# A change to a kernel

A Trainium2 kernel in raw Bass. Each change is traced through the code before it is run; then its result is given, and at the end why.

## The inputs

From the reference program:

~~~python
D_MODEL = 1024
BATCH = 1
SEQ = 256
DEPTH = 2
EPS = 1e-6
D_FF = -(-8 * D_MODEL // (3 * 256)) * 256
POOL_WINDOWS = (2, 4, 8, 16)
POOL_WIDTH = D_MODEL // 2
POOL_GROUP = POOL_WIDTH // len(POOL_WINDOWS)
HGRN_HEADS = 4
HGRN_DK = 128
HGRN_DV = (D_MODEL // 2) // HGRN_HEADS
HGRN_CHUNK = 64
HGRN_KW = HGRN_HEADS * HGRN_DK
HGRN_VW = HGRN_HEADS * HGRN_DV
HYB_IN = POOL_WIDTH + 2 * HGRN_KW + 2 * HGRN_VW
HYB_OUT = POOL_WIDTH + HGRN_VW
DIL_GROUPS = ((128, 1), (512, 4), (2048, 16))
ATT_HEADS_PER_GROUP = 8
ATT_HEAD_DIM = 64
ATT_GROUP_WIDTH = ATT_HEADS_PER_GROUP * ATT_HEAD_DIM
N_ATT_HEADS = len(DIL_GROUPS) * ATT_HEADS_PER_GROUP
ATT_QKV = 3 * len(DIL_GROUPS) * ATT_GROUP_WIDTH
ATT_OUT = ATT_GROUP_WIDTH
REL_BUCKETS = 32
REL_MAX_DIST = 2048
N_HYB = (DEPTH + 1) // 2
N_ATT = DEPTH // 2
HEAD_DIM = 128
BLOCK = 128
GRID_W = 64
NEG_INF = -1e30
RET_HEADS = D_MODEL // 256
RET_DK = 128
RET_DV = 256
RET_CHUNK = 128
RET_THETA = 10000.0
SWA_KV_HEADS = 2
def setup_inputs(seed=0):
    out = dict(first_inputs(seed))
    for name, value in second_inputs(seed + 1).items():
        if name != "x":
            out[name + "_2"] = value
    return out
def setup_inputs(seed=0):
    import zlib
    import numpy as np
    out = dict(_drawn_inputs(seed))
    spreads = {}
    factors = {'ret_norm_2': 4.264,
     'swa_q_norm_2': 8.0,
     'swa_k_norm_2': 8.0,
     'swa_sink_2': 8.0,
     'ax_q_norm_2': 8.0,
     'ax_k_norm_2': 8.0}
    for name, (base, spread) in spreads.items():
        noise = np.random.default_rng([zlib.crc32(name.encode()), seed]).standard_normal(out[name].shape)
        drawn = base * np.exp(spread * noise) if base else spread * noise
        out[name] = __import__('jax').numpy.asarray(drawn.astype(out[name].dtype))
    for name, factor in factors.items():
        out[name] = (out[name] * factor).astype(out[name].dtype)
    return out
~~~

## The kernel

This version passes the check below. Parts that the changes do not touch are left out, as marked.

~~~python
from contextlib import ExitStack
import concourse.bass as bass
from concourse import mybir
F32 = mybir.dt.float32
F32R = mybir.dt.float32r
ALU = mybir.AluOpType
ACT = mybir.ActivationFunctionType
AX = mybir.AxisListType.X
P = 128
S = 256
D = 1024
KD = D // P
# ... lines 13 to 27 left out
PHASES = [("hyb_in", 10), ("hyb_out", 4), ("ffn0", 3 * NG1), ("qkv", 18), ("att_out", 2), ("ffn1", 3 * NG1),
          ("even_in", 18), ("even_out", 8), ("mlp0", 2 * NG2), ("odd_in", 6), ("odd_out", 4), ("mlp1", 2 * NG2)]
# ... lines 30 to 37 left out
BLOCK0 = {"hyb_in": 0, "qkv": 5, "even_in": 14, "odd_in": 23}
Y_DONE = [2 * FIRST[_name] for _name in ("ffn0", "qkv", "ffn1", "even_in", "mlp0", "odd_in", "mlp1")] + [HALVES]
COLS, _n = {}, 0
for _name, _k in [("c", 8), ("g_pre", 32), ("b_shift", 32), ("b_scale", 32), ("g_two", 32), ("pool_scale", 4),
                  ("lb", 4), ("hgrn_norm", 1), ("ret_norm", 8), ("swa_q", 1), ("swa_k", 1), ("ax_q", 1), ("ax_k", 1)]:
    COLS[_name] = _n
    _n += _k
NCOLS = _n
# ... lines 46 to 49 left out
proj_free
gate_ready hid_ready hhid_hi hhid_lo
mrelu mhid mhid_hi mhid_lo
band_in lb_step lb_act pool_d pool_dc pool_y pool_yc
# ... lines 54 to 63 stand in the diff
    with ExitStack() as ctx:
        s = {name: ctx.enter_context(nc.semaphore(name)) for name in SEMS}
        raw_in = [s[f"raw_in{i}"] for i in range(RAW)]
        ada_in = [s["ada_in0"], s["ada_in1"]]
        bias_in = [s["bias_in0"], s["bias_in1"], s["bias_in2"]]
        def sb(stack, name, shape, dt=F32):
            return stack.enter_context(nc.sbuf_tensor(name, shape, dt))
        ps = ctx.enter_context(nc.psum_tensor("ps", [P, 8, 512], F32))
# ... lines 72 to 79 left out
        cols = sb(ctx, "cols", [P, NCOLS])
# ... lines 81 to 87 left out
        with ExitStack() as first:
# ... lines 89 to 92 left out
            with ExitStack() as r:
                xn1 = sb(r, "xn1", [P, 2, D])
                h321 = sb(r, "h321", [P, 2, 512])
                vtab = sb(r, "vtab", [33, 24 + 8])
# ... lines 97 to 136 left out
        with ExitStack() as r:
            f3 = sb(r, "f3", [P, 26, S])
            tok3 = sb(r, "tok3", [P, 2, 1280])
            sq3 = sb(r, "sq3", [P, 2, 512])
            rs3 = sb(r, "rs3", [P, 2, 512])
# ... lines 142 to 148 stand in the diff
            prob3 = sb(r, "prob3", [P, 3, 512])
            pt3 = sb(r, "pt3", [P, 2, 512])
            yhi3 = sb(r, "yhi3", [P, 8, S], F32R)
# ... lines 152 to 156 left out
        def col(name, i=0, n=1):
            return cols[:, COLS[name] + i:COLS[name] + i + n]
# ... lines 159 to 164 left out
        def bcast(ap, n):
            return ap.unsqueeze(1).to_broadcast([ap.shape[0], n, ap.shape[1]])
        def row_of(ap, n):
# ... lines 168 to 174 stand in the diff
            if b < 14:
                return 2 * (b % 3)
            return 4 + 2 * ((b - (14 if b < 23 else 23)) % 2)
# ... lines 178 to 196 left out
        def splits_after(j, k):
            if j == 0:
                return [(k + 1) // 2] if k in (1, 3, 5) else []
            at = (3, 7) if j % 2 == 0 else (7, 7)
            return [next_halves(j)[i] for i in range(2) if at[i] == k]
# ... lines 202 to 259 left out
        def _(sp):
# ... lines 261 to 312 left out
            proj(FIRST["even_in"], t["w_in_even_2"][0], EVEN)
# ... lines 314 to 316 left out
            load(FIRST["odd_in"], 0, src_up(t["w_in_odd_2"][0], ODD_K))
            proj(FIRST["odd_in"] + 1, t["w_in_odd_2"][0], ODD_Q)
            load(FIRST["odd_in"] + 5, 0, src_up(t["w_in_odd_2"][0], ODD_V))
# ... lines 320 to 322 left out
            for i in range(4):
                tt, c = i // 2, slice((i % 2) * 512, (i % 2 + 1) * 512)
# ... lines 325 to 328 left out
        def _(pool):
# ... lines 330 to 369 left out
                              [[1, P], [DH * VLEN_DIL, DG], [1, S]])
                pool.dma_start(dbias[:, h % 2, :, :], src).then_inc(DL_BIAS[h % 2], 16)
# ... lines 372 to 378 stand in the diff
                if h >= 3:
                    pool.wait_ge(s["sw_z"], 2 * (h - 2))
                src = bass.AP(t["vec_swa"].tensor, t["vec_swa"].offset + h * VLEN_SWA, [[1, P], [1, 3 * P]])
# ... lines 382 to 388 stand in the diff
            def split(H, it=0):
                if isinstance(it, int) and H >= HALVES:
# ... lines 391 to 397 left out
            def evac(b, done, kind, dst, f, tok, it=0, per=0):
                act.wait_ge(s["pe_used"], done + 12 * it)
                pair = pair_of(b)
                if kind == "B":
                    out = f[:, bass.ds(dst + per * it, 4), :].rearrange("p a (i t) -> p a i t", i=2)
                    A.copy(out, unpaired(flat(pair), 4)).then_inc(s["proj_free"], 1)
                elif kind == "A":
                    A.copy(tok[:, :, dst:dst + 512].rearrange("p a (i t) -> p a i t", i=2),
                           unpaired(flat(pair), 2)).then_inc(s["proj_free"], 1)
                else:
                    A.copy(f[:, dst[0]:dst[0] + 2, :].rearrange("p a (i t) -> p a i t", i=2),
                           unpaired(ps[:, pair, :], 2))
                    A.copy(tok[:, :, dst[1]:dst[1] + 256].rearrange("p a (i t) -> p a i t", i=2),
                           unpaired(ps[:, pair + 1, :], 2)) \
                        .then_inc(s["proj_free"], 1)
            def proj(name, blocks, f, tok, at=0, it=0, per=0, last=None):
                for b, (kind, _, dst) in enumerate(blocks):
                    for q in range(4):
                        if b == last and q == 3:
                            evac(BLOCK0[name] + at + b, 2 * FIRST[name] + 4 * (at + b + 1), kind, dst, f, tok, it, per)
                        split(2 * (FIRST[name] + 2 * (at + b)) + 4 + q, it)
                    if b != last:
                        evac(BLOCK0[name] + at + b, 2 * FIRST[name] + 4 * (at + b + 1), kind, dst, f, tok, it, per)
# ... lines 421 to 432 left out
            def square_y(p, i):
                c = slice((i % 2) * 512, (i % 2 + 1) * 512)
# ... lines 435 to 437 left out
            def square_x(j, i):
                c = slice((i % 2) * 512, (i % 2 + 1) * 512)
# ... lines 440 to 442 left out
            def root(dst, half, total, sem_mean, n, sem_root):
                act.wait_ge(s[sem_mean], n)
                small_n[0] += 1
                A.activation(dst, half, ACT.Ln, bias=total, scale=1.0 / D).then_inc(s["act_step"], 1)
# ... lines 447 to 542 left out
            act.dma_start(cols[:, :], t["cols"]).then_inc(s["cols_in"], 16)
            act.dma_start(ident[:, :], t["ident"]).then_inc(s["const_in"], 16)
            act.dma_start(vtab[:, :], t["vtab"]).then_inc(s["const_in"], 16)
# ... lines 546 to 575 left out
            for b in range(3):
                proj("hyb_in", HYB[b:b + 1], f1, tok1, b)
                if b == 1:
                    act.wait_ge(s["proj_free"], 2)
# ... lines 580 to 595 left out
            act.wait_ge(s["proj_free"], 3)
# ... lines 597 to 635 left out
            act.wait_ge(s["proj_free"], 5)
# ... lines 637 to 705 left out
            f3l = f3[:, :, :].rearrange("p a b -> p (a b)")
# ... lines 707 to 711 left out
            def sw_square(i):
                act.wait_ge(s["proj_free"], 15 + (i + 1) // 2)
                if i >= 2:
                    act.wait_ge(s["nr_ssq"], i - 1)
                A.activation(sq3[:, i % 2, :], f3l[:, SWA_CHUNKS[i]:SWA_CHUNKS[i] + 512], ACT.Square) \
                    .then_inc(s["nr_sq"], 1)
            def sw_root(i):
                act.wait_ge(s["nr_ssq"], i + 1)
                if i >= 2:
                    act.wait_ge(s["nr_done"], i - 1)
                rsqrt(rs3[:, i % 2, :], ps[:, SWA_SSQ_BANK[i], :], 1.0 / P, s["nr_ln"], i + 1, s["nr_r"])
            def sw_khi(i):
                act.wait_ge(s["nr_done"], i + 1)
                A.copy(qkhi[:, i, :], f3l[:, SWA_CHUNKS[i]:SWA_CHUNKS[i] + 512]).then_inc(s["qkv_hi"], 1)
            def sw_exp(h):
                act.wait_ge(s["sw_z"], 2 * h + 2)
                for u in range(2):
                    p = prob3[:, h % 3, u * S:(u + 1) * S]
                    A.activation(p, p, ACT.Exp, scale=-1.0, bias=small[:, 0, 2 * h + u:2 * h + u + 1],
                                 accum_out=small[:, 1, 2 * h + u:2 * h + u + 1]).then_inc(s["sw_e"], 1)
                A.activation(small[:, 3, 2 * h:2 * h + 2], small[:, 0, 2 * h:2 * h + 2], ACT.Exp,
                             bias=sinkt[:, h:h + 1]).then_inc(s["sw_sink"], 1)
            def sw_copy(h):
                act.wait_ge(s["sw_t"], h + 1)
                if h >= 2:
                    act.wait_ge(s["sw_o"], h - 1)
                A.copy(pt3[:, h % 2, :], ps[:, 2, :]).then_inc(s["sw_tc"], 1)
            def sw_yhi(i):
                act.wait_ge(s["sw_o"], 2 * i + 2)
# ... lines 741 to 754 left out
            def ret_hi(h):
                act.wait_ge(s["rt_g"], h + 1)
                A.copy(hhi[:, 2 * h:2 * h + 2, :].rearrange("p a b -> p (a b)"),
                       f3l[:, 2048 + 512 * h:2560 + 512 * h]).then_inc(s["rt_hi"], 1)
# ... lines 759 to 860 left out
            act.wait_ge(s["proj_free"], 23)
# ... lines 862 to 881 left out
            def ax_square(i):
                act.wait_ge(s["proj_free"], 24 + (i + 1) // 2)
                if i >= 2:
                    act.wait_ge(s["ax_ssq"], i - 1)
                A.activation(sq3[:, i % 2, :], f3l[:, AX_CHUNKS[i]:AX_CHUNKS[i] + 512], ACT.Square) \
                    .then_inc(s["ax_sq"], 1)
            def ax_root(i):
                act.wait_ge(s["ax_ssq"], i + 1)
                if i >= 2:
                    act.wait_ge(s["ax_done"], i - 1)
                rsqrt(rs3[:, i % 2, :], ps[:, AX_SSQ_BANK[i], :], 1.0 / P, s["ax_ln"], i + 1, s["ax_r"])
            def ax_hi(i):
                act.wait_ge(s["ax_roped"], i + 1)
                A.copy(qkhi[:, i, :], f3l[:, AX_CHUNKS[i]:AX_CHUNKS[i] + 512]).then_inc(s["ax_khi"], 1)
            def ax_exp(h):
                act.wait_ge(s["ax_z"], h + 1)
                if h >= 3:
                    act.wait_ge(s["ax_t"], h - 2)
                for u in range(2):
                    A.activation(prob3[:, h % 3, u * S:(u + 1) * S], ps[:, h % 2, u * S:(u + 1) * S], ACT.Exp,
                                 bias=small[:, 0, 2 * h + u:2 * h + u + 1],
                                 accum_out=small[:, 1, 2 * h + u:2 * h + u + 1]).then_inc(s["ax_e"], 1)
            def ax_copy(h):
                act.wait_ge(s["ax_t"], h + 1)
                if h >= 2:
                    act.wait_ge(s["ax_o"], h - 1)
                A.copy(pt4[:, h % 2, :], ps[:, 2, :]).then_inc(s["ax_tc"], 1)
            def ax_yhi(i):
                act.wait_ge(s["ax_o"], 2 * i + 2)
                A.copy(y3[i], ps[:, 3, :]).then_inc(s["ax_hi"], 1)
# ... lines 912 to 914 left out
            A.copy(f3[:, 8:10, :].rearrange("p a (i t) -> p a i t", i=2), unpaired(ps[:, 4, :], 2)) \
                .then_inc(s["proj_free"], 1)
# ... lines 917 to 944 left out
            A.copy(tok3[:, :, 0:256].rearrange("p a (i t) -> p a i t", i=2), unpaired(ps[:, 7, :], 2)) \
                .then_inc(s["proj_free"], 1)
            act.wait_ge(s["ax_ssq"], 5)
            act.wait_ge(s["ax_done"], 3)
            A.activation(rs3[:, 0, :], ps[:, AX_SSQ_BANK[4], :], ACT.Ln, bias=eps[:, 0:1], scale=1.0 / P) \
                .then_inc(s["ax_ln"], 1)
# ... lines 951 to 953 left out
            act.wait_ge(s["ax_ln"], 5)
            A.activation(rs3[:, 0, :], rs3[:, 0, :], ACT.Exp, scale=-0.5).then_inc(s["ax_r"], 1)
# ... lines 956 to 981 left out
        def _(dve):
            V = nc.vector
            steps = [0]
            def link(ins):
                steps[0] += 1
                ins.then_inc(s["dve_step"], 1)
                dve.wait_ge(s["dve_step"], steps[0])
# ... lines 989 to 995 left out
            def ada_item(acc, b, n, k, it=0):
# ... lines 997 to 1002 left out
                else:
                    dve.wait_ge(s["ada_step"], 8 * b + k + 16 * it)
                    ins = V.scalar_tensor_tensor(out=out, in0=ada_ring[:, kh, kk, :], scalar=sc[:, k:k + 1],
# ... lines 1006 to 1010 left out
            def ada_first(a):
                dve.wait_ge(raw_in[a % RAW], 16 * (a // RAW + 1))
                mine = [kk for kk in range(4) if kk not in ada_direct(a)]
                for kk in mine:
# ... lines 1015 to 1018 left out
                    else:
                        ins = V.scalar_tensor_tensor(out=out, in0=w, scalar=sc[:, k:k + 1], in1=out, op0=ALU.mult,
# ... lines 1021 to 1036 left out
            def gate_add(j, bank):
                dve.wait_ge(s["gates_sum"], j + 1)
                dve.wait_ge(s[f"wrow_in{j % 2}"], 16 * (j // 2 + 1))
                V.tensor_tensor(gg[:, j % 2, :], flat(bank), gg[:, j % 2, :], ALU.add).then_inc(s["gate_added"], 1)
            def gate_gain(j):
                dve.wait_ge(s["gate_added"], j + 1)
                dve.wait_ge(s["grow_in"], 16 * (j + 1))
                V.tensor_tensor(gg[:, j % 2, :], gg[:, j % 2, :], grow[:, :], ALU.mult).then_inc(s["gates_ready"], 1)
# ... lines 1045 to 1050 left out
            def mean_y(p, tt):
                dve.wait_ge(s["ssq_y"], 4 * p + 2 * tt + 1)
                V.tensor_scalar(small[:, 5, 5 + tt:6 + tt], stat[:, 2 * tt:2 * tt + 1], 1.0 / D, EPS, ALU.mult,
                                ALU.add).then_inc(s["mean_y"], 1)
            def mean_x(j, tt):
                dve.wait_ge(s["ssq_x"], 4 * j + 2 * tt + 1)
                V.tensor_scalar(small[:, 5, 7 + tt:8 + tt], stat[:, 4 + 2 * tt:5 + 2 * tt], 1.0 / D, EPS, ALU.mult,
                                ALU.add).then_inc(s["mean_x"], 1)
# ... lines 1059 to 1065 left out
            def update_x(p, tt):
                dve.wait_ge(s["root_y"], 2 * p + tt + 1)
                dve.wait_ge(s["y_gated"], 4 * p + 2 * tt + 2)
                for i in (2 * tt, 2 * tt + 1):
                    V.scalar_tensor_tensor(out=x[:, tt, cols_of(i)], in0=xn_of(p)[1][:, i % 2, :],
                                           scalar=r_y[:, tt:tt + 1], in1=x[:, tt, cols_of(i)], op0=ALU.mult,
                                           op1=ALU.add).then_inc(s["x_ready"], 1)
# ... lines 1073 to 1106 left out
            def pre(j):
                def shifted(k):
# ... lines 1109 to 1111 left out
                    V.tensor_scalar(h32_slot(j, k), turned_ps(j, k), scol[:, j, k:k + 1], shcol[:, j, k:k + 1],
                                    ALU.mult, ALU.add).then_inc(s["h32_ready"], 1)
                if j < 4:
                    shifted(1)
                for k in range(KD):
# ... lines 1117 to 1123 left out
                    else:
                        dve.wait_ge(s["hhi_ready"], 8 * j + bank_last(j, k) + 1)
                        V.scalar_tensor_tensor(out=lo, in0=turned_ps(j, k), scalar=scol[:, j, k:k + 1], in1=hi,
                                               op0=ALU.mult, op1=ALU.subtract).then_inc(s["hlo_ready"], 1)
# ... lines 1128 to 1192 left out
            link(V.tensor_scalar(col("ax_q"), col("ax_q"), HEAD_SCALE, None, ALU.mult))
# ... lines 1194 to 1211 left out
            V.tensor_scalar(lbt[:, 4:8], lbt[:, 0:4], -1.0, 1.0, ALU.mult, ALU.add).then_inc(s["lb_done"], 1)
# ... lines 1213 to 1224 left out
            V.tensor_tensor(QG, fl[:, 0:1024], fl[:, 1024:2048], ALU.mult).then_inc(s["hg_prep"], 1)
# ... lines 1226 to 1235 left out
            def level(lv):
# ... lines 1237 to 1248 left out
                V.tensor_tensor(tot[1][:, 0:nb], t3[:, :, 0], t3[:, :, 1], ALU.mult).then_inc(s["hg_step"], 1)
# ... lines 1250 to 1269 left out
            for c in range(2):
# ... lines 1271 to 1275 left out
                V.tensor_tensor(yv, yv, fl[:, 2048 + 512 * c:2560 + 512 * c], ALU.mult).then_inc(s["hg_fin"], 1)
# ... lines 1277 to 1321 left out
            def dl_norm(p):
                dve.wait_ge(s["dl_o"], p + 1)
                V.tensor_tensor(yd, ps[:, 2, 0:S], pt2[:, 18 * P:20 * P], ALU.mult).then_inc(s["dl_y"], 1)
# ... lines 1325 to 1356 left out
            f3l = f3[:, :, :].rearrange("p a b -> p (a b)")
            f3rl = f3r[:, :, :].rearrange("p a b -> p (a b)")
            HE, HX = 2 * FIRST["even_in"], 2 * FIRST["even_out"]
            def next_split(b, q):
                split(HE + 4 * b + 4 + q)
            def sw_norm(i):
                dve.wait_ge(s["nr_r"], i + 1)
                f = f3l[:, SWA_CHUNKS[i]:SWA_CHUNKS[i] + 512]
                V.scalar_tensor_tensor(out=f, in0=f, scalar=col("swa_q" if i else "swa_k"), in1=rs3[:, i % 2, :],
                                       op0=ALU.mult, op1=ALU.mult).then_inc(s["nr_done"], 1)
            def sw_klo(i):
                dve.wait_ge(s["qkv_hi"], i + 1)
                c = slice(SWA_CHUNKS[i], SWA_CHUNKS[i] + 512)
                V.tensor_tensor(f3rl[:, c], f3l[:, c], qkhi[:, i, :].bitcast(F32), ALU.subtract) \
                    .then_inc(s["qkv_lo"], 1)
            def sw_scores(h):
# ... lines 1373 to 1377 left out
                for u in range(2):
                    win = bass.AP(full.tensor, full.offset + 3 * P - 1 - u * P, [list(full.ap[0]), [-1, S]])
                    V.tensor_tensor_reduce(out=prob3[:, h % 3, u * S:(u + 1) * S], in0=ps[:, h % 2, u * S:(u + 1) * S],
                                           in1=win, scale=-1.0, scalar=nsink[:, h:h + 1], op0=ALU.add, op1=ALU.min,
                                           accum_out=small[:, 0, 2 * h + u:2 * h + u + 1]).then_inc(s["sw_z"], 1)
            def sw_divide(h):
                l = small[:, 1, 2 * h:2 * h + 2]
                dve.wait_ge(s["sw_e"], 2 * h + 2)
                dve.wait_ge(s["sw_sink"], h + 1)
                link(V.tensor_tensor(l, l, small[:, 3, 2 * h:2 * h + 2], ALU.add))
                link(V.reciprocal(small[:, 4, 2 * h:2 * h + 2], l))
                for u in range(2):
                    p = prob3[:, h % 3, u * S:(u + 1) * S]
                    ins = V.tensor_scalar(p, p, small[:, 4, 2 * h + u:2 * h + u + 1], None, ALU.mult)
                ins.then_inc(s["sw_pn"], 1)
            def sw_ylo(i):
                dve.wait_ge(s["sw_hi"], i + 1)
                V.tensor_tensor(ylo3[:, 2 * i:2 * i + 2, :].rearrange("p a b -> p (a b)"), ps[:, 3, :],
                                yhi3[:, 2 * i:2 * i + 2, :].rearrange("p a b -> p (a b)").bitcast(F32),
                                ALU.subtract).then_inc(s["sw_lo"], 1)
            def decay_of(h):
                dve.wait_ge(s["dec_step"], 3)
                V.tensor_scalar(decay[:, h, :], dist[:, 0, :], lgam[:, 0, h:h + 1], None, ALU.mult) \
                    .then_inc(s["dec_step"], 1)
                dve.wait_ge(s["dec_step"], 4 + 2 * h)
# ... lines 1403 to 1417 stand in the diff
                dve.wait_ge(s["sw_t"], 8)
                if h >= 2:
                    dve.wait_ge(s["rt_o"], h - 1)
                V.scalar_tensor_tensor(out=prob3[:, h % 2, :], in0=ps[:, h % 2, :], scalar=HEAD_SCALE,
                                       in1=decay[:, h, :], op0=ALU.mult, op1=ALU.mult).then_inc(s["rt_p"], 1)
            def ret_norm(h):
                dve.wait_ge(s["rt_r"], h + 1)
                for c in range(2):
                    V.scalar_tensor_tensor(out=f3l[:, 4096 + 512 * h + c * S:4096 + 512 * h + (c + 1) * S],
                                           in0=ps[:, 2, c * S:(c + 1) * S],
                                           scalar=col("ret_norm", 2 * h + c),
                                           in1=rs3[:, h % 2, 0:S], op0=ALU.mult, op1=ALU.mult).then_inc(s["rt_y"], 1)
            def ret_gate(h):
                dve.wait_ge(s["rt_sig"], h + 1)
                dve.wait_ge(s["rt_y"], 2 * h + 2)
                g = f3l[:, 2048 + 512 * h:2560 + 512 * h]
                V.tensor_tensor(g, g, f3l[:, 4096 + 512 * h:4608 + 512 * h], ALU.mult).then_inc(s["rt_g"], 1)
            def ret_lo(h):
                dve.wait_ge(s["rt_hi"], h + 1)
                V.tensor_tensor(hlo[:, 2 * h:2 * h + 2, :].rearrange("p a b -> p (a b)"),
                                f3l[:, 2048 + 512 * h:2560 + 512 * h],
                                hhi[:, 2 * h:2 * h + 2, :].rearrange("p a b -> p (a b)").bitcast(F32),
# ... lines 1440 to 1446 stand in the diff
            next_split(0, 2)
            next_split(0, 3)
# ... lines 1449 to 1553 left out
            def ax_norm(i):
                dve.wait_ge(s["ax_r"], i + 1)
                f = f3l[:, AX_CHUNKS[i]:AX_CHUNKS[i] + 512]
                V.scalar_tensor_tensor(out=f, in0=f, scalar=col("ax_q" if i else "ax_k"), in1=rs3[:, i % 2, :],
                                       op0=ALU.mult, op1=ALU.mult).then_inc(s["ax_done"], 1)
# ... lines 1559 to 1569 stand in the diff
                V.tensor_tensor(f3rl[:, c], f3l[:, c], qkhi[:, i, :].bitcast(F32), ALU.subtract) \
                    .then_inc(s["ax_klo"], 1)
            def ax_max(h):
                dve.wait_ge(s["ax_s"], h + 1)
                V.tensor_reduce(small[:, 0, 2 * h:2 * h + 2], ps[:, h % 2, :].rearrange("p (u s) -> p u s", u=2), AX,
                                ALU.max, negate=True).then_inc(s["ax_z"], 1)
            def ax_divide(h):
                dve.wait_ge(s["ax_e"], 2 * h + 2)
                link(V.reciprocal(small[:, 4, 2 * h:2 * h + 2], small[:, 1, 2 * h:2 * h + 2]))
                for u in range(2):
                    p = prob3[:, h % 3, u * S:(u + 1) * S]
                    ins = V.tensor_scalar(p, p, small[:, 4, 2 * h + u:2 * h + u + 1], None, ALU.mult)
                ins.then_inc(s["ax_pn"], 1)
            def ax_ylo(i):
                dve.wait_ge(s["ax_hi"], i + 1)
                V.tensor_tensor(hlo[:, 2 * i:2 * i + 2, :].rearrange("p a b -> p (a b)"), ps[:, 3, :],
                                hhi[:, 2 * i:2 * i + 2, :].rearrange("p a b -> p (a b)").bitcast(F32),
                                ALU.subtract).then_inc(s["ax_lo"], 1)
# ... lines 1588 to 1594 stand in the diff
            split(H0 + 8)
            ax_klo(0)
            split(H0 + 9)
# ... lines 1598 to 1602 left out
            ax_klo(1)
            ax_rope(2)
            ax_max(0)
            ax_klo(2)
# ... lines 1607 to 1618 left out
            ax_klo(3)
# ... lines 1620 to 1627 left out
            ax_klo(4)
# ... lines 1629 to 1647 left out
        def _(pe):
            def mm(out, lhsT, rhs, first=True, last=True):
                return pe.matmul(out, lhsT, rhs, start=first, stop=last, skip_group_check=True)
            def three(out, stat_hi, stat_lo, mov_hi, mov_lo, first, last):
                mm(out, stat_hi, mov_hi, first, False)
                mm(out, stat_hi, mov_lo, False, False)
# ... lines 1654 to 1659 left out
            def half(H, it, k):
# ... lines 1661 to 1664 left out
            def proj(name, blocks, at=0, it=0, j=None):
                for i, (kind, _, _) in enumerate(blocks):
# ... lines 1667 to 1669 left out
                    if b >= 3:
                        pe.wait_ge(s["proj_free"], free_for(b) + 3 * it)
# ... lines 1672 to 1830 left out
            mm(ps[0:8, 7, :], vtab[:, 24:32], voh[:, 3 * VLEN_DIL:]).then_inc(s["vec_dil"], 1)
# ... lines 1832 to 1846 left out
            pe.wait_ge(s["proj_free"], 1)
# ... lines 1848 to 1855 left out
            def level_scores(lv):
# ... lines 1857 to 1864 left out
                if lv == NM - 1:
                    pe.wait_ge(s["proj_free"], 4)
# ... lines 1867 to 1875 left out
            for i in range(8):
                b = 3 + i // 4
                if i % 4 == 0:
                    pe.wait_ge(s["proj_free"], b - 2)
# ... lines 1880 to 1887 left out
            pe.wait_ge(s["proj_free"], 5)
# ... lines 1889 to 1932 left out
            pe.wait_ge(s["proj_free"], 12)
# ... lines 1934 to 1950 left out
            def dl_turn(p, i):
                n = 5 * p + i
                pe.wait_ge(s["dl_e"], 4 * p + (2 if i < 2 else 4))
                if n < 2:
                    pe.wait_ge(s["proj_free"], 14 if n else 10)
# ... lines 1956 to 1992 left out
            pe.wait_ge(s["proj_free"], 11)
            for q in range(4):
                proj_half("A", pair_of(13), HV + q, q)
                if q == 1:
                    pe.wait_ge(s["proj_free"], 13)
# ... lines 1998 to 2024 left out
            f3l = f3[:, :, :].rearrange("p a b -> p (a b)")
            HE, HX = 2 * FIRST["even_in"], 2 * FIRST["even_out"]
            def even_half(b, q):
                if q == 0:
                    pe.wait_ge(s["proj_free"], free_for(14 + b))
                proj_half(EVEN[b][0], pair_of(14 + b), HE + 4 * b + q, q)
            def sw_sums(i):
                pe.wait_ge(s["nr_sq"], i + 1)
                if i >= 3:
                    pe.wait_ge(s["sw_tc"], i - 2)
                if i == 4:
                    pe.wait_ge(s["nr_r"], 4)
                mm(ps[:, SWA_SSQ_BANK[i], :], ones[:, :], sq3[:, i % 2, :]).then_inc(s["nr_ssq"], 1)
            def sw_scores(h):
# ... lines 2039 to 2041 left out
                else:
                    pe.wait_ge(s["nr_r"], 2 + h)
                kh = qkhi[:, 0, (h // 4) * S:(h // 4 + 1) * S]
                qh = qkhi[:, 1 + h // 2, (h % 2) * S:(h % 2 + 1) * S]
                for u in range(2):
                    q = slice((1 - u) * P, (2 - u) * P)
# ... lines 2048 to 2050 left out
            def sw_turn(h):
                pe.wait_ge(s["sw_pn"], h + 1)
                if h:
                    pe.wait_ge(s["sw_tc"], h)
                    pe.wait_ge(s["nr_r"], min(h, 2) + 3)
# ... lines 2056 to 2060 left out
            def sw_values(h):
                pe.wait_ge(s["sw_tc"], h + 1)
                if h and h % 2 == 0:
                    pe.wait_ge(s["sw_lo"], h // 2)
                a = 1024 + (h // 4) * P
                for st in range(2):
# ... lines 2067 to 2081 stand in the diff
                    pe.wait_ge(s["rt_p"], h - 1)
                for i in range(2):
                    m = mm(ps[:, h % 2, i * S:(i + 1) * S], f3[:, 4 + h, i * P:(i + 1) * P], f3[:, h, :])
                m.then_inc(s["rt_s"], 1)
            def ret_out(h):
# ... lines 2087 to 2089 left out
                for c in range(2):
                    for i in range(2):
                        m = mm(ps[:, 2, c * S:(c + 1) * S], tok3[:, i, h * S + c * P:h * S + (c + 1) * P],
                               prob3[:, h % 2, i * S:(i + 1) * S], i == 0, i == 1)
                m.then_inc(s["rt_o"], 1)
            def ret_sums(h):
# ... lines 2096 to 2098 left out
                for c in range(2):
                    m = mm(ps[:, 3, 0:S], ones[:, :], sq3[:, h % 2, c * S:(c + 1) * S], c == 0, c == 1)
                m.then_inc(s["rt_ssq"], 1)
            def even_out(e):
                hi, lo = (yhi3, ylo3) if e < 8 else (hhi, hlo)
                c = e % 8 // 2
                pe.wait_ge(s["sw_lo" if e < 8 else "rt_lo"], c + 1)
                if e == 0:
                    pe.wait_ge(s["proj_free"], 23)
                down_half(HX + e, 0, hi[:, 2 * c:2 * c + 2, :], lo[:, 2 * c:2 * c + 2, :], e % 2, e == 0)
            proj("even_in", EVEN[0:1], 0, j=4)
# ... lines 2110 to 2156 left out
            even_half(6, 1)
            sw_values(6)
            even_half(6, 2)
# ... lines 2160 to 2170 stand in the diff
            ret_scores(0)
            even_half(8, 0)
            ret_scores(1)
# ... lines 2174 to 2196 left out
            mlp(FIRST["mlp0"], 0, 5, 4)
            turn(6, 6)
            HI, HO = 2 * FIRST["odd_in"], 2 * FIRST["odd_out"]
# ... lines 2200 to 2217 stand in the diff
                    q = slice((1 - u) * P, (2 - u) * P)
                    m = three(ps[:, h % 2, u * S:(u + 1) * S], qh[:, q], f3r[:, h, q],
                              kh, f3r[:, 8 + h // 4, :], u == 0, u == 1)
                m.then_inc(s["ax_s"], 1)
            def ax_turn(h):
# ... lines 2223 to 2230 stand in the diff
                                         prob3[:, h % 3, u * S + st * P:u * S + (st + 1) * P], ident[:, :])
# ... lines 2232 to 2240 stand in the diff
                    m = mm(ps[:, 3, (h % 2) * S:(h % 2 + 1) * S], tok3[:, st, a:a + P],
                           pt4[:, h % 2, st * S:(st + 1) * S], st == 0, st == 1)
                m.then_inc(s["ax_o"], 1)
            def ax_out(i, tokens=(0, 1), last=True):
                pe.wait_ge(s["ax_lo"], i // 2 + 1)
# ... lines 2246 to 2248 left out
            def value_part(h, parts):
                wh, wl = half(HI + 10 + h, 0, 4)
                for kk in parts:
                    k = 4 * h + kk
                    for tt in range(2):
                        ts = slice(tt * P, (tt + 1) * P)
# ... lines 2255 to 2258 left out
            up(HI, 0, 4, 6)
            pe.wait_ge(s["proj_free"], free_for(24))
            proj_half("B", 6, HI + 2, 0)
# ... lines 2262 to 2280 stand in the diff
            ax_scores(1)
            proj_half("B", 4, HI + 9, 3, parts=(1,))
            pe.wait_ge(s["proj_free"], 25)
# ... lines 2284 to 2290 left out
            value_part(1, (2, 3))
            ax_sums(4)
            ax_turn(2)
# ... lines 2294 to 2306 stand in the diff
            ax_turn(4)
            ax_out(2)
# ... lines 2309 to 2321 left out
            pe.wait_ge(s["ax_lo"], 4)
# ... lines 2323 to 2325 left out
def constants():
    import numpy as np
    f = np.float32
    s_, t_ = np.arange(S)[:, None], np.arange(S)[None, :]
    out = {"ident": np.eye(P, dtype=f)}
    band = np.zeros((P, 2, 4, S), f)
    for g, win in enumerate((2, 4, 8, 16)):
        m = ((s_ <= t_) & (s_ > t_ - win)) / np.minimum(t_ + 1, win) - (s_ == t_)
        band[:, :, g, :] = m.astype(f).reshape(2, P, S).transpose(1, 0, 2)
    out["band"] = band.reshape(P, 2048)
    a, b = np.arange(P)[:, None], np.arange(P)[None, :]
    masks = [a == b] + [(a // (2 * m) == b // (2 * m)) & (a // m % 2 == 0) & (b // m % 2 == 1)
                        for m in (1, 2, 4, 8, 16, 32, 64)]
    out["masks"] = np.stack(masks, 1).astype(f)
    voh = np.zeros((33, 3 * VLEN_DIL + VLEN_SWA), f)
    voh[32] = NEG
    rel = 127 - np.arange(VLEN_DIL)
    dist = -rel
    df = np.maximum(dist, 1).astype(f)
    large = 16 + (np.log(df / f(16)) / f(np.log(2048 / 16)) * f(16)).astype(np.int32)
    bucket = np.where(dist < 16, dist, np.minimum(large, 31))
    for g, (win, dil) in enumerate(((128, 1), (512, 4), (2048, 16))):
        ok = (dist >= 0) & (dist % dil == 0) & (dist // dil <= win // dil) & (dist < S)
        i = np.nonzero(ok)[0]
        voh[bucket[i], g * VLEN_DIL + i] = 1
        voh[32, g * VLEN_DIL + i] = 0
    rel = 255 - np.arange(VLEN_SWA)
    n = np.abs(rel)
    nf = np.maximum(n, 1).astype(f)
    large = 8 + (np.log(nf / f(8)) / f(np.log(128 / 8)) * f(8)).astype(np.int32)
    bucket = np.where(rel > 0, 16, 0) + np.where(n < 8, n, np.minimum(large, 15))
    i = np.nonzero(n <= 128)[0]
# ... lines 2358 to 2360 left out
    d = (t_ - s_).astype(f).reshape(2, P, S).transpose(1, 0, 2)
    out["dist"] = np.stack([np.maximum(d, 0), np.maximum(-d, 0)], 1).reshape(P, 2, 512)
# ... lines 2363 to 2384 stand in the diff
    b = np.asarray(v["ada_b"]).reshape(4, 3, D)
    parts = {
        "c": c(v["c"]), "g_pre": c(v["norm_pre"]), "b_shift": c(b[:, 0]), "b_scale": c(b[:, 1]),
# ... lines 2388 to 2399 stand in the diff
def kernel(**inputs):
    import numpy as np
# ... lines 2402 to 2404 left out
    arrays = {name: np.ascontiguousarray(inputs[name]) for name in DIRECT}
# ... lines 2406 to 2408 left out
    for name, a in arrays.items():
        t[name] = nc.dram_tensor(f"in_{name}", a.shape, mybir.dt.from_np(a.dtype), kind="ExternalInput").ap()
# ... lines 2411 to 2416 left out
~~~

## The check

Each version is built for the chip and then run in the instruction-level simulator with its race detector on. The run must end, and the outputs must be finite and agree with the reference within bounds. A version can fail by a data race, a semaphore race, a deadlock, NaN or inf, wrong values, a read of memory that it has not written, or a refusal by the build. The simulator fills memory that was never written with NaN and refuses most reads of bytes that still belong to an earlier tile.

## Change 1, to the kernel above

~~~diff
--- before.py
+++ after.py
@@ -54,10 +54,10 @@
 sig_ready hg_prep hg_scores hg_masked hg_merged hg_step hg_copied hg_o hg_sq hg_ssq hg_r hg_ln hg_fin hyb_hi hyb_lo
 vec_dil vec_dil_c vec_out vec_swa
 bias_in0 bias_in1 bias_in2 dl_bias0 dl_bias1 dl_s0 dl_s dl_z dl_e dl_t dl_tc dl_td dl_o dl_r dl_y dl_yhi dl_ylo gate_added
-even_in nr_sq nr_ssq nr_ln nr_r nr_done rp_rot rp_done
+even_in nr_sq nr_ssq nr_ln nr_r nr_done rp_done
 dec_step dec_ready rt_sig rt_g rt_s rt_p rt_o rt_sq rt_ssq rt_ln rt_r rt_y rt_hi rt_lo
 sw_s sw_z sw_e sw_pn sw_t sw_tc sw_tl sw_o qkv_hi qkv_lo sw_sink sw_hi sw_lo
-ax_sq ax_ssq ax_ln ax_r ax_done ax_rot ax_roped ax_khi ax_klo ax_s ax_z ax_e ax_pn ax_t ax_tc ax_o ax_hi ax_lo
+ax_sq ax_ssq ax_ln ax_r ax_done ax_roped ax_khi ax_klo ax_s ax_z ax_e ax_pn ax_t ax_tc ax_o ax_hi ax_lo
 out_done dve_step act_step one_ready
 """.split()
 def program(nc, t):
@@ -142,7 +142,6 @@
             dist = sb(r, "dist", [P, 2, 512])
             decay = sb(r, "decay", [P, HL, 512])
             rope = sb(r, "rope", [P, 2, S])
-            rotm = sb(r, "rotm", [P, P])
             lgam = sb(r, "lgam", [P, 4, 8])
             sinkt = sb(r, "sinkt", [P, 8])
             sbias = sb(r, "sbias", [P, 3, 3 * P])
@@ -168,7 +167,7 @@
             return bass.AP(ap.tensor, ap.offset, [[0, P], [1, n]])
         SWA_CHUNKS = [24 * S] + [16 * S + 512 * i for i in range(4)]
         AX_CHUNKS = [8 * S] + [512 * i for i in range(4)]
-        AX_SSQ_BANK, AX_ROT_BANK = (0, 0, 1, 6, 4), (1, 2, 3, 0, 1)
+        AX_SSQ_BANK = (0, 0, 1, 6, 4)
         def pair_of(b):
             if b in (12, 13):
                 return (6, 1)[b - 12]
@@ -372,7 +371,6 @@
             pool.wait_ge(s["hlo_ready"], 8 * 5)
             pool.dma_start(dist[:, :, :], t["dist"]).then_inc(s["even_in"], 16)
             pool.dma_start(rope[:, :, :], t["rope_ret"]).then_inc(s["even_in"], 16)
-            pool.dma_start(rotm[:, :], t["rot_ret"]).then_inc(s["even_in"], 16)
             pool.dma_start(lgam[:, 0, :], row_of(t["ret_decay_logit_2"], 8)).then_inc(s["even_in"], 16)
             pool.dma_start(sinkt[:, :], row_of(t["swa_sink_2"], 8)).then_inc(s["even_in"], 16)
             for h in range(8):
@@ -382,7 +380,6 @@
                 pool.dma_start(sbias[:, h % 3, :], src).then_inc(bias_in[h % 3], 16)
             pool.wait_ge(s["hlo_ready"], 8 * 7)
             pool.dma_start(rope[:, :, :], t["rope_ax"]).then_inc(s["even_in"], 16)
-            pool.dma_start(rotm[:, :], t["rot_ax"]).then_inc(s["even_in"], 16)
         @block.scalar
         def _(act):
             A = nc.scalar
@@ -1403,15 +1400,17 @@
                 V.scalar_tensor_tensor(out=decay[:, h, :], in0=dist[:, 1, :], scalar=lgam[:, 0, 4 + h:5 + h],
                                        in1=decay[:, h, :], op0=ALU.mult, op1=ALU.add) \
                     .then_inc(s["dec_step"], 1)
+            def rotate(f, r):
+                for to, at in ((slice(0, 64), slice(64, P)), (slice(64, P), slice(0, 64))):
+                    V.tensor_tensor(r[to], f[at], bcast(rope[at, 1, :], 2), ALU.mult)
+                link(V.tensor_tensor(f, f, bcast(rope[:, 0, :], 2), ALU.mult))
+                return V.tensor_tensor(f, f, r, ALU.add)
             def ret_rope(i):
                 f = f3l[:, 512 * i:512 * i + 512].rearrange("p (a b) -> p a b", a=2)
                 r = pt3[:, i % 2, :].rearrange("p (a b) -> p a b", a=2)
-                dve.wait_ge(s["rp_rot"], i + 1)
+                dve.wait_ge(s["proj_free"], 20 + i // 2)
                 dve.wait_ge(s["sw_o"], 8)
-                V.tensor_tensor(f, f, bcast(rope[:, 0, :], 2), ALU.mult)
-                link(V.tensor_tensor(r, ps[:, i, :].rearrange("p (a b) -> p a b", a=2), bcast(rope[:, 1, :], 2),
-                                     ALU.mult))
-                V.tensor_tensor(f, f, r, ALU.add).then_inc(s["rp_done"], 1)
+                rotate(f, r).then_inc(s["rp_done"], 1)
             def ret_scores(h):
                 dve.wait_ge(s["rt_s"], h + 1)
                 dve.wait_ge(s["dec_ready"], 2 + h)
@@ -1440,7 +1439,7 @@
                                 ALU.subtract).then_inc(s["rt_lo"], 1)
             next_split(0, 0)
             next_split(0, 1)
-            dve.wait_ge(s["even_in"], 16 * 5)
+            dve.wait_ge(s["even_in"], 16 * 4)
             V.tensor_scalar(nsink[:, :], sinkt[:, :], -1.0, None, ALU.mult)
             link(V.tensor_scalar(lgam[:, 2, :], lgam[:, 0, :], -1.0, None, ALU.mult))
             V.tensor_tensor(lgam[:, 1, :], lgam[:, 0, :], lgam[:, 2, :], ALU.min).then_inc(s["dec_step"], 1)
@@ -1559,11 +1558,8 @@
             def ax_rope(i):
                 f = f3l[:, AX_CHUNKS[i]:AX_CHUNKS[i] + 512].rearrange("p (a b) -> p a b", a=2)
                 r = pt3[:, i % 2, :].rearrange("p (a b) -> p a b", a=2)
-                dve.wait_ge(s["ax_rot"], i + 1)
-                V.tensor_tensor(f, f, bcast(rope[:, 0, :], 2), ALU.mult)
-                link(V.tensor_tensor(r, ps[:, AX_ROT_BANK[i], :].rearrange("p (a b) -> p a b", a=2),
-                                     bcast(rope[:, 1, :], 2), ALU.mult))
-                V.tensor_tensor(f, f, r, ALU.add).then_inc(s["ax_roped"], 1)
+                dve.wait_ge(s["ax_done"], i + 1)
+                rotate(f, r).then_inc(s["ax_roped"], 1)
             def ax_klo(i):
                 dve.wait_ge(s["ax_khi"], i + 1)
                 c = slice(AX_CHUNKS[i], AX_CHUNKS[i] + 512)
@@ -1588,7 +1584,7 @@
             split(H0 + 4)
             split(H0 + 5)
             split(H0 + 6)
-            dve.wait_ge(s["even_in"], 16 * 7)
+            dve.wait_ge(s["even_in"], 16 * 5)
             ax_norm(0)
             split(H0 + 7)
             ax_rope(0)
@@ -2067,15 +2063,6 @@
                     m = mm(ps[:, 3, (h % 2) * S:(h % 2 + 1) * S], tok3[:, st, a:a + P],
                            pt3[:, h % 2, st * S:(st + 1) * S], st == 0, st == 1)
                 m.then_inc(s["sw_o"], 1)
-            def ret_rotate(i):
-                pe.wait_ge(s["proj_free"], 20 + i // 2)
-                if i < 2:
-                    pe.wait_ge(s["sw_e"], 2 * (6 + i) + 2)
-                elif i == 2:
-                    pe.wait_ge(s["sw_tc"], 8)
-                else:
-                    pe.wait_ge(s["sw_lo"], 4)
-                mm(ps[:, i, :], rotm[:, :], f3l[:, 512 * i:512 * i + 512]).then_inc(s["rp_rot"], 1)
             def ret_scores(h):
                 pe.wait_ge(s["rp_done"], 4)
                 if h >= 2:
@@ -2160,11 +2147,7 @@
             sw_turn(7)
             even_half(6, 3)
             sw_values(7)
-            ret_rotate(0)
-            ret_rotate(1)
             even_half(7, 0)
-            ret_rotate(2)
-            ret_rotate(3)
             even_half(7, 1)
             even_half(7, 2)
             even_half(7, 3)
@@ -2200,18 +2183,12 @@
             def ax_sums(i):
                 pe.wait_ge(s["ax_sq"], i + 1)
                 mm(ps[:, AX_SSQ_BANK[i], :], ones[:, :], sq3[:, i % 2, :]).then_inc(s["ax_ssq"], 1)
-            def ax_rotate(i):
-                pe.wait_ge(s["ax_done"], i + 1)
-                c = slice(AX_CHUNKS[i], AX_CHUNKS[i] + 512)
-                mm(ps[:, AX_ROT_BANK[i], :], rotm[:, :], f3l[:, c]).then_inc(s["ax_rot"], 1)
             def ax_scores(h):
                 pe.wait_ge(s["ax_klo"], 2 + h // 2)
                 if h < 2:
                     pe.wait_ge(s["ax_r"], 2 + h)
                 else:
                     pe.wait_ge(s["ax_e"], 2 * h - 2)
-                if 4 <= h < 6:
-                    pe.wait_ge(s["ax_roped"], h)
                 kh = qkhi[:, 0, (h // 4) * S:(h // 4 + 1) * S]
                 qh = qkhi[:, 1 + h // 2, (h % 2) * S:(h % 2 + 1) * S]
                 for u in range(2):
@@ -2223,8 +2200,6 @@
                 pe.wait_ge(s["ax_pn"], h + 1)
                 if h:
                     pe.wait_ge(s["ax_tc"], h)
-                else:
-                    pe.wait_ge(s["ax_roped"], 2)
                 for u in range(2):
                     for st in range(2):
                         m = pe.transpose(ps[:, 2, st * S + (1 - u) * P:st * S + (2 - u) * P],
@@ -2232,9 +2207,7 @@
                 m.then_inc(s["ax_t"], 1)
             def ax_values(h):
                 pe.wait_ge(s["ax_tc"], h + 1)
-                if h == 0:
-                    pe.wait_ge(s["ax_roped"], 3)
-                elif h % 2 == 0:
+                if h and h % 2 == 0:
                     pe.wait_ge(s["ax_lo"], h // 2)
                 a = (h // 4) * P
                 for st in range(2):
@@ -2262,19 +2235,14 @@
             proj_half("B", 6, HI + 3, 1)
             ax_sums(0)
             proj_half("B", 6, HI + 4, 2)
-            pe.wait_ge(s["even_in"], 16 * 7)
-            ax_rotate(0)
             proj_half("B", 6, HI + 5, 3)
             pe.wait_ge(s["proj_free"], free_for(25))
             proj_half("B", 4, HI + 6, 0)
             ax_sums(1)
-            pe.wait_ge(s["ax_roped"], 1)
             ax_sums(2)
             proj_half("B", 4, HI + 7, 1, parts=(0,))
-            ax_rotate(1)
             proj_half("B", 4, HI + 7, 1, parts=(1,))
             proj_half("B", 4, HI + 8, 2, parts=(0,))
-            ax_rotate(2)
             proj_half("B", 4, HI + 8, 2, parts=(1,))
             ax_scores(0)
             proj_half("B", 4, HI + 9, 3, parts=(0,))
@@ -2294,13 +2262,11 @@
             pe.wait_ge(s["proj_free"], 27)
             ax_values(0)
             ax_values(1)
-            ax_rotate(3)
             pe.wait_ge(s["ax_ln"], 5)
             ax_out(0)
             ax_values(2)
             ax_scores(4)
             ax_turn(3)
-            ax_rotate(4)
             ax_out(1)
             ax_values(3)
             ax_scores(5)
@@ -2363,22 +2329,18 @@
     def angles(pos, dim):
         inv = f(10000.0) ** (-np.arange(0, dim, 2, dtype=f) / f(dim))
         return (pos.astype(f)[:, None] * inv[None, :]).astype(f).T
-    def rotation(half):
-        r = np.zeros((P, P), f)
-        for j in range(P):
-            low = j % (2 * half) < half
-            r[j + half if low else j - half, j] = -1 if low else 1
-        return r
+    sign = np.where(np.arange(P) < 64, f(1), f(-1))[:, None]
     a = np.concatenate([angles(np.arange(S), P)] * 2)
-    out["rope_ret"] = np.stack([np.cos(a), np.sin(a)], 1)
-    out["rot_ret"] = rotation(64)
+    out["rope_ret"] = np.stack([np.cos(a), np.sin(a) * sign], 1)
     ar, ac = angles(np.arange(S) // 64, 64), angles(np.arange(S) % 64, 64)
-    a = np.concatenate([ar, ar, ac, ac])
-    out["rope_ax"] = np.stack([np.cos(a), np.sin(a)], 1)
-    out["rot_ax"] = rotation(32)
+    a = np.concatenate([ar, ac, ar, ac])
+    out["rope_ax"] = np.stack([np.cos(a), np.sin(a) * sign], 1)
     return {k: np.ascontiguousarray(v) for k, v in out.items()}
 def layout(v):
     import numpy as np
+    def halves_apart(a):
+        a = np.asarray(a)
+        return a.reshape(a.shape[:-1] + (-1, 2, 2, 32)).swapaxes(-3, -2).reshape(a.shape)
     def c(a):
         a = np.asarray(a).reshape(-1, P)
         return a.T
@@ -2388,12 +2350,14 @@
         "g_two": c(np.stack([v["norm_mix_2"][0], v["norm_mlp_2"][0], v["norm_mix_2"][1], v["norm_mlp_2"][1]])),
         "pool_scale": c(v["pool_scale"]), "lb": c(v["hgrn_lb_logits"]), "hgrn_norm": c(v["hgrn_out_norm"]),
         "ret_norm": c(v["ret_norm_2"]), "swa_q": c(v["swa_q_norm_2"]), "swa_k": c(v["swa_k_norm_2"]),
-        "ax_q": c(v["ax_q_norm_2"]), "ax_k": c(v["ax_k_norm_2"]),
+        "ax_q": c(halves_apart(v["ax_q_norm_2"])), "ax_k": c(halves_apart(v["ax_k_norm_2"])),
     }
     cols = np.concatenate([parts[name] for name in COLS], 1)
     tables = np.concatenate([np.asarray(v["rel_bias"]), np.asarray(v["t5_table_2"])], 1)
     vtab = np.concatenate([tables, np.ones((1, 32), tables.dtype)], 0)
-    return {"cols": np.ascontiguousarray(cols), "vtab": np.ascontiguousarray(vtab)}
+    w = np.array(v["w_in_odd_2"])
+    w[..., :1280] = halves_apart(w[..., :1280])
+    return {"cols": np.ascontiguousarray(cols), "vtab": np.ascontiguousarray(vtab), "w_in_odd_2": w}
 DIRECT = ["x", "ada_w", "ada_b", "norm_post", "ffn_w_in", "ffn_w_out", "hyb_w_in", "hyb_w_out", "pool_w", "att_w_qkv",
           "att_w_out", "w_in_even_2", "w_out_even_2", "ret_decay_logit_2", "swa_sink_2", "w_in_odd_2", "w_out_odd_2",
           "w_mlp_up_2", "w_mlp_down_2"]
~~~

### Trace

1. The hunks, in order.
- Semaphores `rp_rot` and `ax_rot` go.
- SBUF tile `rotm` goes; `AX_ROT_BANK` (1, 2, 3, 0, 1) goes.
- Pool queue: two `rotm` loads go, so `even_in` counts 4 loads and then 1.
- DVE: new `rotate`; `ret_rope` waits `proj_free`; `ax_rope` waits `ax_done`.
- DVE `even_in` waits become 16*4 and 16*5.
- PE: `ret_rotate` goes (banks 0 to 3, with waits on `sw_e`, `sw_tc`, `sw_lo`); `ax_rotate` goes, with `ax_roped` waits in `ax_scores`, `ax_turn`, `ax_values` and before `ax_sums(2)`, and an `even_in` wait.
- Host: `rope_*` sine rows get a sign, axial angles are reordered, `ax_q`, `ax_k` and `w_in_odd_2[..., :1280]` are permuted.

2. `even_in`. The loads are `dist`, `rope`, `lgam`, `sinkt`: 4*16 = 64, then `rope_ax`: 80. Can 64 be met by a mixture? The fifth load waits `hlo_ready` 8*7, which DVE raises in a phase after its own wait at 16*4. So 64 means all four landed, and 80 all five. The same wait keeps `rope_ax` from overwriting `rope` while the retention phase reads it.

3. Retention arithmetic. The old matrix gives output j < 64 the value -f[j+64], and output j >= 64 the value f[j-64]. The first trip of `rotate` writes `r[0:64] = f[64:128] * rope[64:128, 1]`, whose sign is -1: -f[j+64] sin. The second writes `r[64:128] = f[0:64] * rope[0:64, 1]`, sign +1. The sine repeats in both halves, so reading it at the source partition is harmless. Values agree.

4. Axial arithmetic. A head was [row low, row high, col low, col high], 32 each, with rotation by 32. `reshape(..., -1, 2, 2, 32).swapaxes(-3, -2)` gives [row low, col low, row high, col high]. Partners are now 64 apart, and the angles `[ar, ac, ar, ac]` match. Columns 0 to 1279 are 8 query heads and 2 key heads of 128; `AX_CHUNKS` covers the same ten f3 rows. The RMS sum and q.k do not change under a permutation shared by q and k, and both gains are permuted. V, from column 1280, is untouched.
Does the device get the permuted weight? `layout` returns it under `w_in_odd_2`, also a name in `DIRECT`. The merge lines are left out; `arrays` begins with the `DIRECT` entries, and the printed loop makes one tensor per name, so a later merge of `layout` would replace the original. That is the natural reading, but the line is not printed.

5. Operand legality. Shapes are [64, 2, 256] on all three operands; `bcast` takes `ap.shape[0]` = 64. Both SBUF inputs of trip one start at partition 64, both of trip two at 0. The Trainium skill's VectorE page puts the hang and the compiler refusal on inputs that start in different quadrants, so neither applies. The output starting 64 partitions away is not part of that test. Everything is fp32 in SBUF.

6. Order inside `rotate`. The final add reads r from two instructions without increments. The link is on the third, `f = f*cos`. Is that enough for r? DVE is a strict FIFO, and the replaced code also left one product unsignalled behind a link, but the hardware argument is stronger. Instruction two writes W = quadrant 2; instruction three writes quadrant 0, so by the VectorE page's held model it starts only after all earlier Vector instructions finish. This also covers the overwrite of f after the two shifted reads. After the wait on `dve_step`, r and f are both complete.

7. `pt3` slots. r is `pt3[:, i % 2]`; both 64-partition halves are written before the add. The last attention readers are PE `sw_values`, covered by `sw_o` 8. `ret_rope(2)` rewrites slot 0 after the linked `ret_rope(1)` on the same FIFO. `ax_rope(0)` and `ax_rope(2)` have `ax_klo(0)` between them, through `ax_khi`, which follows `ax_roped`. No overlap remains.

8. Data into `ret_rope`. It waits `proj_free` 20 + i//2: 20, 20, 21, 21, exactly the thresholds PE used before reading the same f3 chunks. The increments come on ACT copies, so these bytes are written. No new PE event is needed, so no cycle arises.

9. Removed `ret_rotate` waits. Bank 0 and 1: PE `ret_scores` waits `rp_done` 4, after DVE's `sw_z` reads of those banks. Bank 2: `sw_values(7)` waited `sw_tc` 8 before. Bank 3: who now protects DVE's `sw_ylo(3)` read from `ret_sums(0)`? In the passing code `ret_rope(3)` waited `rp_rot` 4, which waited `sw_lo` 4, so `sw_ylo(3)` must precede `ret_rope(3)` in the DVE queue or that code would hang. Hence `rp_done` 4, awaited before `ret_scores(0)`, implies `sw_lo` 4. Closed without the hidden lines.

10. Bank 0 in the axial phase is the sharpest place. `ax_sums(0)` and `ax_sums(1)` both write it, and `ax_rotate(0)` used to wait `ax_done` 1 between them. Now `ax_sums(1)` waits only `ax_sq` 2 and `free_for(25)`. Can it overwrite before ACT's `ax_root(0)` reads? `ax_square(1)` waits `proj_free` 25, raised by ACT's evacuation of block 24, which needs PE's HI+5. In the passing code HI+5 stood behind `ax_rotate(0)`, hence behind `ax_root(0)`; so `ax_root(0)` must sit before that evacuation in the ACT queue. `ax_square(1)` follows the evacuation. ACT is strict FIFO, so `ax_sq` 2 implies that the bank 0 read ended.

11. The other banks. `ax_sums(2)` writes bank 1 after `ax_sq` 3; the removed `ax_roped` 1 wait guarded only the rotation's reader. Turned activations in the low banks must have been split before the HI projections could use them. `ax_scores(0)` waits `ax_r` 2 and `ax_scores(1)` waits `ax_r` 3, covering both sums. `ax_scores(4)` has `ax_e` 6, so bank 0's head 2 is read, and `ax_klo` 4, which already implies `ax_roped` 4; `ax_scores(5)` likewise with `ax_e` 8. Bank 2 at `ax_turn(0)` and bank 3 at `ax_values(0)` lost their rotated readers. `ax_out(0)` waits `ax_ln` 5, behind `ax_root(3)` on ACT.

12. `ax_rope` waits `ax_done` i+1, from `ax_norm(i)`, earlier in the same queue because the old rotation needed it there. ACT reads f again only after `ax_roped`. `ax_square(i)` read f before `ax_ssq`, then `ax_r`, then `ax_norm`. No hang and no unordered read.

13. Forecast: no fault is established. The riskiest access is `ax_sums(1)` rewriting bank 0, closed by `act.wait_ge(s["proj_free"], 24 + (i + 1) // 2)` together with ACT order. The residual risk is the unprinted merge of the permuted weight and how strictly the shifted in-place sequence in `rotate` is judged. The version is expected to pass.

Verdict before the run: it passes the check (chance of passing: 85 in 100).

### Result

The version failed with a data race.

~~~text
RaceCondition: Single-core race (core 0)
WRITE(f3) without proper synchronization with prior op READ(f3) which is DVE instruction #793, but this WRITE is only synchronized with DVE instructions through #788.
Prior Instruction I-4281 : DVE TensorTensor wait:S[sw_o]>=8 out=[dt.float32@pt3_set:[[1024, 64], [1, 512]]] in=[dt.float32@f3_set+425984:[[6656, 64], [1, 512]], dt.float32@rope_set+33024:[[512, 64], [0, 2], [1, 256]]] op=AluOpType.mult 
Current Instruction I-4283 : DVE TensorTensor out=[dt.float32@f3_set:[[6656, 128], [1, 512]]] in=[dt.float32@f3_set:[[6656, 128], [1, 512]], dt.float32@rope_set:[[512, 128], [0, 2], [1, 256]]] op=AluOpType.mult  update:S[dve_step]++1
~~~

## Trying a fix

The message pairs I-4281, DVE instruction #793, with I-4283. I-4281 is the first trip of `rotate`: its f3 input starts at +425984, which is 64 rows of 6656, so it reads partitions 64 to 127, and it writes `pt3[0:64]`. I-4283 is the cosine product, which overwrites f on all 128 partitions. Its queue is known complete only through #788. The second trip reads partitions 0 to 63 of the same f and is equally exposed. The new `rotate` put both reads before the overwrite, with the only `link` on the overwrite itself. Step 6 trusted queue order and the held model; the check accepts neither as completion. A repair must wait for both reads before f changes. Mending the shared `rotate` covers `ret_rope` and `ax_rope`. The existing second link must stay for the add.

~~~diff
--- before.py
+++ after.py
@@ -1403,5 +1403,6 @@
             def rotate(f, r):
                 for to, at in ((slice(0, 64), slice(64, P)), (slice(64, P), slice(0, 64))):
-                    V.tensor_tensor(r[to], f[at], bcast(rope[at, 1, :], 2), ALU.mult)
+                    ins = V.tensor_tensor(r[to], f[at], bcast(rope[at, 1, :], 2), ALU.mult)
+                link(ins)
                 link(V.tensor_tensor(f, f, bcast(rope[:, 0, :], 2), ALU.mult))
                 return V.tensor_tensor(f, f, r, ALU.add)
~~~

The new link sits on the second trip. The replaced code let one link cover the product issued just before it on DVE, so this link should cover the first trip too, and f is then overwritten only after both reads. `steps[0]` keeps the `dve_step` counts consistent, with nine more increments, and no space is added. What remains is a fault the first one hid: the unprinted merge of the permuted weight, or a PSUM bank after the removed rotations. Both look sound. Chance of passing: 86 in 100.

The patched version passed the check.

The pass confirms that a wait between the shifted products and the in-place cosine product orders both reads of `f`; the patched version was not run on a chip. The patch cures the fault and keeps the rotation off PE. It gives up only a possible overlap of these products, which the held model already excludes. `ax_rope` is mended through the same `rotate`, though no message showed it failing. No printed place needs another mend.

## Why change 1 failed

The deciding rule is the race detector's: DVE queue order alone does not order an overwrite after an earlier read. Before the change PE made the rotation, and the waits on `rp_rot` and `ax_rot` ordered its read of `f` before the in-place product. By the held model on the Trainium skill's VectorE page, the differing output quadrants would order the overwrite on a chip too; no chip run is shown.

The trace in hindsight. Step 6 named the right access, "the overwrite of f after the two shifted reads", and closed it with "W = quadrant 2; instruction three writes quadrant 0". The held calculation is right, but the step assumed that the race detector credits it.

The step also leaned on the replaced code leaving one product unsignalled before a `link`. There, nothing in `ret_rope` read `f` before the in-place product, and the wait of the `link` stood between that product and the add that overwrote `f` again. The patched version uses that same pattern for the two shifted products.

Step 12's "no unordered read" covered only ACT and DVE's normalisation and missed that `ax_rope` uses the same `rotate`. Step 13 did mention "how strictly the shifted in-place sequence in `rotate` is judged", but only as residual risk behind `ax_sums(1)`.

To carry over. When VectorE instructions read a buffer and a later VectorE instruction overwrites it, as can arise when a cross-engine step moves onto VectorE, look for a semaphore wait before the overwrite that covers the earlier reads; a wait after it, or the held model, does not satisfy this race detector.
